# A change to a kernel

A Trainium2 kernel in raw Bass. Each change is traced through the code before it is run; then its result is given, and at the end why.

## The inputs

From the reference program:

~~~python
D_MODEL = 1024
BATCH = 1
SEQ = 512
DEPTH = 2
GRID_W = 64
CTX_LEN = 256
N_MIXERS = 2
BLK = 128
WINDOW = 128
ROPE_BASE = 10000.0
EPS = 1e-6
NEG_INF = -1e30
A_HEADS = 16
A_KV_HEADS = 4
A_GROUP = A_HEADS // A_KV_HEADS
A_HEAD_DIM = 64
A_WIDTH = A_HEADS * A_HEAD_DIM
A_KV_WIDTH = A_KV_HEADS * A_HEAD_DIM
A_IN = A_WIDTH + 2 * A_KV_WIDTH + A_WIDTH
B_HEADS = 16
B_NOPE = 64
B_ROPE = 32
B_V = 64
B_Q_RANK = 256
B_KV_RANK = 128
B_WIDTH = B_HEADS * B_V
B_IN = B_Q_RANK + B_KV_RANK + B_ROPE + B_WIDTH
CHUNK = 64
HEAD_DIM = 64
ROPE_THETA = 10000.0
A_Q_HEADS = (D_MODEL // 2) // HEAD_DIM
A_KV_HEADS_2 = A_Q_HEADS // 4
A_WINDOW = 128
A_PREV_CHUNKS = A_WINDOW // CHUNK
B_KEY_DIM = 128
B_VAL_DIM = 128
B_HEADS_2 = (D_MODEL // 2) // B_VAL_DIM
B_BLOCK = 32
C_HEADS = D_MODEL // HEAD_DIM
C_PREV_CHUNKS = 8
REL_CLIP = 128
D_FF = 2816
CONV_WIDTH = 3
A_Q_DIM = A_Q_HEADS * HEAD_DIM
A_KV_DIM = A_KV_HEADS_2 * HEAD_DIM
B_QK_DIM = B_HEADS_2 * B_KEY_DIM
ODD_IN = 3 * C_DIM
def setup_inputs(seed=0):
    out = dict(first_inputs(seed))
    for name, value in second_inputs(seed + 1).items():
        if name != "x":
            out[name + "_2"] = value
    return out
def setup_inputs(seed=0):
    import zlib
    import numpy as np
    out = dict(_drawn_inputs(seed))
    spreads = {}
    factors = {'norm_g_0': 4.621,
     'a_sinks_0': 8.0,
     'norm_g_1': 7.003,
     'b_q_norm_1': 8.0,
     'b_kv_norm_1': 4.59,
     'even_sinks_2': 8.0,
     'hgrn_norm_w_2': 3.477,
     'ffn_conv_b_2': 3.54}
    for name, (base, spread) in spreads.items():
        noise = np.random.default_rng([zlib.crc32(name.encode()), seed]).standard_normal(out[name].shape)
        drawn = base * np.exp(spread * noise) if base else spread * noise
        out[name] = __import__('jax').numpy.asarray(drawn.astype(out[name].dtype))
    for name, factor in factors.items():
        out[name] = (out[name] * factor).astype(out[name].dtype)
    return out
~~~

## The kernel

This version passes the check below. Parts that the changes do not touch are left out, as marked.

~~~python
from contextlib import ExitStack
import numpy as np
import concourse.bass as bass
from concourse import mybir
F32 = mybir.dt.float32
BF16 = mybir.dt.bfloat16
F32R = mybir.dt.float32r
U8 = mybir.dt.uint8
U32 = mybir.dt.uint32
ALU = mybir.AluOpType
ACT = mybir.ActivationFunctionType
AX_X = mybir.AxisListType.X
P = 128
D = 1024
KC = D // P
S = 512
# ... lines 17 to 20 left out
NEG = -1e30
# ... lines 22 to 44 left out
    def mark(self, *key):
        self.n += 1
        self.values[(self.name, key)] = self.n
        return self.sem, 1
# ... lines 49 to 53 left out
def build(nc, d, out, band_dram, values, final):
    ctx = ExitStack()
    with ctx:
        def sb(name, shape, dt=F32):
            return ctx.enter_context(nc.sbuf_tensor(name, shape, dt))
        def signal(name):
            return Signal(ctx.enter_context(nc.semaphore(name)), name, values, final)
        ps = ctx.enter_context(nc.psum_tensor("ps", [P, 8, 512], F32))
# ... lines 62 to 69 left out
        SQR = AR + 18688
# ... lines 71 to 78 left out
        ARENA = over("ARENA", AR, 18688)
# ... lines 80 to 82 left out
        BC = over("BC", SQR, 512)[:, :]
        OT = over("OT", SQR + 512, 512)[:, :]
# ... lines 85 to 89 left out
        def arena_r(name, offset, n, width=S):
            return over(name, AR + offset, n * width, F32R)[:, :].rearrange("p (k r) -> p k r", r=width)
        a_oh, a_ol = arena_r("a_oh", 0, 8, R), arena_r("a_ol", 10752, 8, R)
        e_oh = [arena_r("e_oh0", 0, 4), arena_r("e_oh1", 7680, 4)]
        e_ol = [arena_r("e_ol0", 9728, 4), arena_r("e_ol1", 11776, 4)]
        o_oh, o_ol = arena_r("o_oh", 0, 8), arena_r("o_ol", 4096, 8)
        PK = KC * R + 6 * S
        a_kh = over("a_kh", PK, 4 * R, F32R)[:, :].rearrange("p (j r) -> p j r", r=R)
        a_kl = arena_r("a_kl", 6144, 4, R)
        a_q2 = [arena_r("a_q2_0", 16896, 2, R),
                over("a_q2_1", SQR, 2 * R, F32R)[:, :].rearrange("p (h r) -> p h r", r=R)]
        e_kh = over("e_kh", PK, 2 * S, F32R)[:, :].rearrange("p (j r) -> p j r", r=S)
        e_kl = arena_r("e_kl", 2048, 2)
        e_q2 = [over(f"e_q2_{i}", PK + (2 + 2 * i) * S, 2 * S, F32R)[:, :].rearrange("p (h r) -> p h r", r=S)
                for i in range(2)]
        o_kh, o_kl, o_q2 = [over(f"o_{n}", PK + 2 * i * S, 2 * S, F32R)[:, :].rearrange("p (b r) -> p b r", r=S)
                            for i, n in enumerate(("kh", "kl", "q2"))]
        o_bh, o_bl = arena_r("o_bh", 13312, 2), arena_r("o_bl", 12288, 2)
        f_h, f_l = arena_r("f_h", 0, 10), arena_r("f_l", 5120, 10)
        ctx.enter_context(nc.sbuf_tensor("regions", [P, max(overlays)], F32))
        XC = sb("XC", [P, KC, R])
        raww = sb("raww", [P, RAW, SLOT])
        WH = sb("WH", [P, SPLIT, SLOT], F32R)
        with nc.sbuf_tensor("PT2", [P, 6 * S], F32) as t:
            PT = [PT0, PT1, t[:, :].rearrange("p (b q) -> p b q", q=S)]
        WL = sb("WL", [P, SPLIT, SLOT], F32R)
        COL = sb("COL", [P, 4 * P])
# ... lines 117 to 145 left out
        names = """grouped stat_made rinv_made split_hi split_lo statted vec_turned x_turned
            act_out dve_out pool_out squared rms_made diag_made h_made x_made
            scores_made turned pv_made max_made exp_made sink_made rcp_made
            pt_dve pt_act o_made spread_made bc_made gated summed act_step dve_step pool_step const_made""".split()
        sg = {n: signal(n) for n in names}
        (grouped, stat_made, rinv_made, split_hi, split_lo, statted, vec_turned, x_turned, act_out, dve_out,
         pool_out, squared, rms_made, diag_made, h_made, x_made, scores_made, turned,
         pv_made, max_made, exp_made, sink_made, rcp_made, pt_dve, pt_act, o_made,
         spread_made, bc_made, gated, summed,
# ... lines 155 to 161 left out
        band_in = [ctx.enter_context(nc.semaphore(f"band_in{i}")) for i in range(2)]
# ... lines 163 to 255 left out
        def claim(pe, b, *next_readers):
            for sgn, key in readers[b]:
                pe.wait_ge(*sgn[key])
            readers[b] = list(next_readers)
            return ps[:, b, :]
# ... lines 261 to 292 left out
        def summed_stat(pe, st, nt):
            claim(pe, 7, (rms_made, (st,)))
# ... lines 295 to 318 left out
        def norm_stat(pe, st, k, nk, nt, which):
            if k == 0:
                claim(pe, 7, (rms_made, (st,)))
# ... lines 322 to 326 left out
        def square_group(pe, st, g):
            if g == 0:
                claim(pe, lin_bank(("ss", st)), (act_out, ("ss", st)))
# ... lines 330 to 334 left out
        def late_stat(pe, st):
            claim(pe, 7, (rms_made, (st,)))
# ... lines 337 to 361 left out
        def late_low(dve, st, k, w):
            dve.wait_ge(*act_out["hh", st, k])
            nc.vector.scalar_tensor_tensor(HL[:, k, 0:S], XC[:, k, 0:S], col("norm_w_2", 8 * w + k),
                                           HH[:, k, 0:S].bitcast(F32), ALU.mult, ALU.subtract)\
                .then_inc(*h_made.mark(st, k))
        def late_recip(dve, st):
            dve.wait_ge(*rms_made[st])
            nc.vector.tensor_tensor(STAT[:, 2, 0:4], STAT[:, 0, 0:4], STAT[:, 0, 0:4], ALU.mult)\
# ... lines 370 to 375 left out
        def norm_recip(dve, st, nt):
            if st in ("s03", "s13"):
                dve.wait_ge(*statted[st, 7])
                nc.vector.scalar_tensor_tensor(STAT[:, 3, 0:nt], STAT[:, 2, 0:nt], EPS, ps[:, 7, 0:nt], ALU.mult, ALU.add)\
# ... lines 380 to 382 left out
        def norm_spread(pe, st, nt, *next_readers):
            pe.wait_ge(*diag_made[st])
            for a, n in [(0, min(nt, 4))] + ([(4, nt - 4)] if nt > 4 else []):
                b = lin_bank(("rinv", st, a))
                claim(pe, b, *next_readers)
# ... lines 388 to 394 left out
            tl = A["jobs"][r]["tiles"][i]
            n = 2 * (A["at"](r, i) % 2)
            return ps[:, n:n + 2, :].rearrange("p a b -> p (a b)")[:, tl["off"]:tl["off"] + tl["n"] * P]
        def att_scores(pe, A, r, i):
            job = A["jobs"][r]
            t = A["at"](r, i)
            n = 2 * (t % 2)
            for b in (n, n + 1):
                claim(pe, b, (exp_made, (A["name"], r, i)))
# ... lines 404 to 406 left out
            for c0, w, lhs, rhs in job["tiles"][i]["parts"]:
                c0 += job["tiles"][i]["off"]
# ... lines 409 to 413 left out
            ins.then_inc(*scores_made.mark(A["name"], r, i))
        def att_max(dve, A, r, i):
            job = A["jobs"][r]
            t = A["at"](r, i)
            nb = NB[:, r % 4, i:i + 1]
            dve.wait_ge(*scores_made[A["name"], r, i])
            if job["sink"] is None:
# ... lines 421 to 424 left out
            nc.vector.tensor_scalar(nb, MX[:, t % 4:t % 4 + 1], -A["scale"],
                                    NSINK[:, job["sink"]:job["sink"] + 1], ALU.mult, ALU.min)\
                .then_inc(*max_made.mark(A["name"], r, i))
        def att_exp(act, A, r, i):
            job = A["jobs"][r]
# ... lines 430 to 434 left out
            nc.scalar.activation(PB[:, t % 4, 0:job["tiles"][i]["n"] * P], score_span(A, r, i), ACT.Exp,
                                 bias=NB[:, r % 4, i:i + 1], scale=A["scale"], accum_out=SUM[:, r % 4, i:i + 1])\
                .then_inc(*exp_made.mark(A["name"], r, i))
            if job["sink"] is not None and i == job["nq"] - 1:
                nc.scalar.activation(ESK[:, r % 4, 0:i + 1], NB[:, r % 4, 0:i + 1], ACT.Exp,
                                     bias=SINK[:, job["sink"]:job["sink"] + 1])\
# ... lines 441 to 450 left out
        def att_spread(pe, A, r):
            key = ("bc", A["name"], r)
            b = t_bank(key)
            claim(pe, b, (bc_made, (A["name"], r)))
# ... lines 455 to 462 left out
        def att_spread_keep(act, A, r):
            act.wait_ge(*spread_made[A["name"], r])
            if r >= 2:
                act.wait_ge(*A["bc_free"](r - 2))
            w = A["jobs"][r]["nq"] * P
            nc.scalar.activation(A["bc"][:, 0:w], bank(("bc", A["name"], r))[:, 0:w], ACT.Copy)\
                .then_inc(*bc_made.mark(A["name"], r))
        def att_turn(pe, A, r, i):
            t = A["at"](r, i)
            pe.wait_ge(*exp_made[A["name"], r, i])
            for g, (first, blks, eng) in enumerate(A["jobs"][r]["tiles"][i]["lots"]):
                key = (A["name"], r, i, g)
                b = t_bank(("t",) + key)
                claim(pe, b, (pt_dve if eng == "dve" else pt_act, key))
# ... lines 477 to 481 left out
            for g, (first, blks, eng) in enumerate(A["jobs"][r]["tiles"][i]["lots"]):
# ... lines 483 to 491 left out
                src = bank(("t",) + key)[:, 0:len(blks) * P].rearrange("p (b q) -> p b q", q=P)
                if eng == "dve":
                    nc.vector.tensor_copy(dst, src).then_inc(*pt_dve.mark(*key))
                else:
                    nc.scalar.activation(dst, src, ACT.Copy).then_inc(*pt_act.mark(*key))
        def att_pv(pe, A, r, q0, q1):
            n = len(A["jobs"][r]["pv"])
            if q0 == 0:
                claim(pe, 7, (o_made, (A["name"], A["jobs"][r]["pair"])))
                for h in (r - 1, r):
                    for i in range(A["jobs"][h]["nq"]):
                        for g, (first, blks, eng) in enumerate(A["jobs"][h]["tiles"][i]["lots"]):
                            pe.wait_ge(*(pt_dve if eng == "dve" else pt_act)[A["name"], h, i, g])
            for q in range(q0, q1):
                for h in (r - 1, r):
                    blk, a, z, v = A["jobs"][h]["pv"][q]
                    p0 = HD * (h % 2)
# ... lines 509 to 559 left out
        def att_pool(pool, A):
            for t in range(A["steps"]):
                if t in A["spread_at"]:
                    q = A["spread_at"][t]
                    g = A["gate"](A["jobs"][q])
                    pool.wait_ge(*bc_made[A["name"], q])
                    nc.gpsimd.tensor_tensor(g, g, A["bc"][:, 0:g.shape[-1]], ALU.mult)\
                        .then_inc(*gated.mark(A["name"], q))
        def pair_q_high(act, A, m, hh):
            p0, q2 = HD * hh, A["q2"][m % 2]
            if m >= 2:
                n = A["per"] * (m - 1) - 1
                act.wait_ge(*scores_made[A["name"], n, A["jobs"][n]["nq"] - 1])
            nc.scalar.activation(q2[p0:p0 + HD, hh, :], A["q"][p0:p0 + HD, m, :], ACT.Copy)\
                .then_inc(*act_out.mark("q2", A["name"], m, hh))
        def pair_q_low(dve, A, m, hh):
            p0, q2 = HD * hh, A["q2"][m % 2]
            dve.wait_ge(*act_out["q2", A["name"], m, hh])
            nc.vector.tensor_tensor(q2[HD - p0:2 * HD - p0, hh, :], A["q"][p0:p0 + HD, m, :],
                                    q2[p0:p0 + HD, hh, :].bitcast(F32), ALU.subtract)\
# ... lines 580 to 582 left out
        def pair_k_low(dve, A, j):
            dve.wait_ge(*act_out["kh", A["name"], j])
            nc.vector.tensor_tensor(A["kl"][:, j, :], A["k"][:, j, :], A["kh"][:, j, :].bitcast(F32), ALU.subtract)\
# ... lines 586 to 613 left out
        def finish_att(A):
# ... lines 615 to 618 left out
            A["seq"] = [(r, i) for r, job in enumerate(jobs) for i in range(job["nq"])]
# ... lines 620 to 638 left out
        def rope_products(dve, key, src, cos, sin, n, swap, made=act_out):
# ... lines 640 to 642 left out
            nc.vector.tensor_tensor(TMP[0:kp, 3, 0:n], src, cos, ALU.mult).then_inc(*dve_out.mark("cosed", *key))
            dve.wait_ge(*dve_out[("swapped",) + key])
            nc.vector.tensor_tensor(TMP[0:kp, 2, 0:n], TMP[0:kp, 2, 0:n], sin, ALU.mult)\
# ... lines 646 to 679 left out
        o_band = part(12288, 1024).rearrange("p (b n) -> p b n", n=512)
# ... lines 681 to 687 left out
        LAT = [("lat", 0, S)]
        BOTH = [("lat", 0, S), ("ctx", S, C)]
        def tile(n, parts, lots, off=0):
            return {"n": n, "parts": parts, "lots": lots, "off": off}
        def a_jobs():
            jobs = []
            for m in range(8):
                for seg in ("lat", "ctx"):
                    for hh in range(2):
# ... lines 697 to 700 left out
                        if seg == "lat":
# ... lines 702 to 720 left out
                        jobs.append({"nq": len(tiles), "tiles": tiles, "pv": pv, "sink": 2 * m + hh, "p0": p0,
                                     "pair": (m, seg)})
            return jobs
        def two_parts(dve, hi, lo, src, done):
            chain(dve, dve_step, nc.vector.tensor_copy(hi, src))
            nc.vector.tensor_tensor(lo, src, hi.bitcast(F32), ALU.subtract).then_inc(*o_made.mark(*done))
        def a_gate(job):
            m, seg = job["pair"]
            return a_g[:, m, 0:S] if seg == "lat" else a_g[:, m, S:R]
        def a_keep(dve, job, r):
            m, seg = job["pair"]
            r0, nr = (0, S) if seg == "lat" else (S, C)
            g = a_gate(job)
            dve.wait_ge(*gated["A", r])
            chain(dve, dve_step, nc.vector.tensor_tensor(g, ps[:, 7, 0:nr], g, ALU.mult))
            two_parts(dve, a_oh[:, m, r0:r0 + nr], a_ol[:, m, r0:r0 + nr], g, ("A", (m, seg)))
        fill_at = {int(2.6 * f): f for f in range(len(fillers) + 1)}
        def a_fill_pe(pe, t):
# ... lines 739 to 741 left out
            if r and r % KC == 0:
                l, g, _ = fillers[r - KC]
                b = t_bank(("mods", l, g))
                claim(pe, b, (dve_out, ("mod", l, g)))
# ... lines 746 to 750 left out
            if r < len(fillers):
                key = ("ada",) + fillers[r]
                b = t_bank(key)
                claim(pe, b, (dve_out, ("mrow", r)))
# ... lines 755 to 786 left out
        ATT_A = pair_prep(finish_att({"name": "A", "jobs": a_jobs(), "scale": HD ** -0.5, "keep_o": a_keep,
# ... lines 788 to 791 left out
                                      "bc": BCA, "bc_free": lambda r: gated["A", r],
                                      "q": a_q, "k": a_k, "q2": a_q2, "kh": a_kh, "kl": a_kl}))
        def b_jobs():
            jobs = []
            for m in range(16):
# ... lines 797 to 804 left out
                jobs.append({"nq": NT, "tiles": tiles, "pv": pv, "sink": None, "p0": p0, "pair": (m // 2, "lat")})
            return jobs
        def b_gate(job):
            return b_g[:, job["pair"][0], :]
        def b_keep(dve, job, r):
            g = b_gate(job)
            dve.wait_ge(*gated["B", r])
            nc.vector.tensor_tensor(g, ps[:, 7, :], g, ALU.mult).then_inc(*o_made.mark("B", job["pair"]))
        def b_prep_pe(pe, m, i):
            if i == 0:
                b = t_bank(("bq", m))
                claim(pe, b, (act_out, ("raw", "bq", m)))
# ... lines 817 to 820 left out
            elif i < 3:
                a, n = ((0, S), (S, C))[i - 1]
                b = t_bank(("bk", m, a))
                claim(pe, b, (act_out, ("bk", m, a)))
                nc.tensor.matmul(ps[0:HD, b, 0:n], b_ukv[:, m * P:m * P + HD], b_ckv[:, a:a + n],
                                 start=True, stop=True).then_inc(*grouped.mark("bk", m, a))
        def b_prep_act(act, m, i):
# ... lines 828 to 833 left out
            elif i < 3:
                a, n = ((0, S), (S, C))[i - 1]
                act.wait_ge(*grouped["bk", m, a])
                if m >= 2:
                    act.wait_ge(*scores_made["B", m - 2, 3])
                nc.scalar.activation(b_k[0:HD, m % 2, a:a + n], bank(("bk", m, a))[0:HD, 0:n], ACT.Copy)\
                    .then_inc(*act_out.mark("bk", m, a))
        def b_prep_dve(dve, m, i):
            if i == 1:
                rope_products(dve, ("bq", m), b_raw[0:96, m % 2, :], ROPE[0:96, 0, :], ROPE[0:96, 1, :], S, swap8)
            elif i == 2:
                if m >= 2:
                    dve.wait_ge(*scores_made["B", m - 2, 3])
# ... lines 847 to 851 left out
        ATT_B = finish_att({"name": "B", "jobs": b_jobs(), "scale": 1.0, "keep_o": b_keep, "gate": b_gate,
                            "bc": BC, "bc_free": lambda r: gated["B", r],
                            "prep_pe": b_prep_pe, "prep_act": b_prep_act, "prep_dve": b_prep_dve,
                            "score_wait": b_wait})
        def e_jobs():
            jobs = []
            for m in range(4):
                for hh in range(2):
# ... lines 860 to 874 left out
                    jobs.append({"nq": NT, "tiles": tiles, "pv": pv, "sink": 16 + 2 * m + hh, "p0": p0,
                                 "pair": (m, "lat")})
            return jobs
        def scaled_parts(dve, name, job, r, hi, lo):
            dve.wait_ge(*bc_made[name, r])
            chain(dve, dve_step, nc.vector.tensor_tensor(OT, ps[:, 7, :], BC, ALU.mult))
            two_parts(dve, hi, lo, OT, (name, job["pair"]))
        def e_keep(dve, job, r):
            m = job["pair"][0]
            scaled_parts(dve, "E", job, r, e_oh[0][:, m, :], e_ol[0][:, m, :])
        ATT_E = pair_prep(finish_att({"name": "E", "jobs": e_jobs(), "scale": HD ** -0.5, "keep_o": e_keep,
                                      "per": 2, "bc": BC, "bc_free": lambda r: o_made["E", (r // 2, "lat")], "q": e_q, "k": e_k, "q2": e_q2, "kh": e_kh, "kl": e_kl}))
        def o_jobs():
            jobs = []
            for m in range(16):
                p0 = HD * (m % 2)
                tiles = []
                for i in range(NT):
                    w = (i + 1) * P
                    parts = [(0, w, o_q2[:, m % 2, i * P:(i + 1) * P], k[:, m % 2, 0:w]) for k in (o_kh, o_kl)]
                    parts += [(0, w, flip[:, :], b[:, m % 2, 512 - w:512]) for b in (o_bh, o_bl)]
                    tiles.append(tile(i + 1, parts, [(0, list(range(i + 1)), ("dve", "act")[i % 2])]))
                pv = [(b, b * P, S, o_v[:, b, m * HD:(m + 1) * HD]) for b in range(NT)]
                jobs.append({"nq": NT, "tiles": tiles, "pv": pv, "sink": None, "p0": p0, "pair": (m // 2, "lat")})
# ... lines 899 to 905 stand in the diff
            if i == 0:
                if m >= 2:
                    act.wait_ge(*scores_made["O", m - 2, 3])
                nc.scalar.activation(o_q2[p0:p0 + HD, m % 2, :], o_q[p0:p0 + HD, m // 2, :], ACT.Copy)
                ins = nc.scalar.activation(o_kh[p0:p0 + HD, m % 2, :], o_k[p0:p0 + HD, m // 2, :], ACT.Copy)
                ins.then_inc(*act_out.mark("oh", m))
# ... lines 912 to 914 left out
        def o_prep_dve(dve, m, i):
            p0 = HD * (m % 2)
            o0 = HD - p0
            if i == 1:
                dve.wait_ge(*act_out["oh", m])
                nc.vector.tensor_tensor(o_q2[o0:o0 + HD, m % 2, :], o_q[p0:p0 + HD, m // 2, :],
                                        o_q2[p0:p0 + HD, m % 2, :].bitcast(F32), ALU.subtract)
            if 0 < i < 3:
                at = (p0, o0)[i - 1]
                ins = nc.vector.tensor_tensor(o_kl[at:at + HD, m % 2, :], o_k[p0:p0 + HD, m // 2, :],
                                              o_kh[p0:p0 + HD, m % 2, :].bitcast(F32), ALU.subtract)
                if i == 2:
                    ins.then_inc(*dve_out.mark("ol", m))
        def o_wait(pe, r, i):
            if i == 0:
                pe.wait_ge(*pool_out["band low", r])
# ... lines 931 to 937 stand in the diff
        mrow0 = ARENA[:, 10240:10240 + 512]
        def sync_program(sp):
            for t in range(6):
                src = d["x"][0, t * P:(t + 1) * P, :] if t < 4 else d["ctx"][0, (t - 4) * P:(t - 3) * P, :]
                sp.dma_start(ARENA[:, t * D:(t + 1) * D], src).then_inc(rows_in, 16)
            sp.wait_ge(consts_in, 16 * values.get("nconst", 1))
# ... lines 944 to 958 left out
        def gpsimd_program(pool):
# ... lines 960 to 970 left out
            nc.gpsimd.tensor_copy(ext[:, 0:384], ext[:, 384:385].to_broadcast([16, 384]))\
                .then_inc(*pool_out.mark("ext"))
            pool.wait_ge(*pool_out["ext"])
# ... lines 974 to 992 left out
            pool.wait_ge(*o_made["E", (3, "lat")])
            for m in range(8):
                split_low(pool, split_keys[split_at["e_o", m] + 2])
                sum_squares(pool, "s01", m, S)
            split_low(pool, ("down", 0, 2, 0))
            for m in range(8):
                split_low(pool, split_keys[split_at["down", 0, 2, m] + 2])
                sum_squares(pool, "s03", m, S)
# ... lines 1001 to 1018 stand in the diff
            split_low(pool, ("down", 1, 2, 0))
            for m in range(8):
                split_low(pool, split_keys[min(split_at["down", 1, 2, m] + 2, len(split_keys) - 1)])
                sum_squares(pool, "s13", m, S)
        low_done = [0]
        def split_low(pool, key):
            while low_done[0] <= split_at[key]:
# ... lines 1026 to 1029 left out
                nc.gpsimd.tensor_tensor(lo, raw_slot(k), hi.bitcast(F32), ALU.subtract).then_inc(*split_lo.mark(k))
                low_done[0] += 1
        def band_row(m):
            return bass.AP(band_dram.tensor, band_dram.offset + m * 768 + 1, [[1, P], [1, 512]])
        def tensor_program(pe):
# ... lines 1035 to 1037 left out
            claim(pe, 7, (dve_out, ("cols",)))
# ... lines 1039 to 1043 left out
            for t in range(6):
                for hf in range(2):
                    b = lin_bank(("xt", t, hf))
                    claim(pe, b, (act_out if hf else dve_out, ("xt", t, hf)))
# ... lines 1048 to 1053 left out
            claim(pe, lin_bank("ada0"), (act_out, ("mrow0",)))
            for k in range(8):
# ... lines 1056 to 1062 left out
                if k == 0:
                    norm_stats(pe, "n0", 8, 6, 0)
                    norm_spread(pe, "n0", 6, (dve_out, ("scaled", "n0", 7)))
            claim(pe, 7, (dve_out, ("modcols",)))
# ... lines 1067 to 1073 left out
            norm_spread(pe, "n1", 6, (dve_out, ("scaled", "n1", 7)))
# ... lines 1075 to 1086 left out
            for t in range(NT):
                for hf in range(2):
                    b = lin_bank(("out", t, hf))
                    claim(pe, b, (act_out if hf else dve_out, ("out", t)))
# ... lines 1091 to 1097 left out
        def lin(pe, stage, key, m, h_, segs, *reader_of, ready=None, split=True):
# ... lines 1099 to 1104 left out
            for name, r0, nr in segs:
                gk = (stage, m, name)
                b = lin_bank(gk)
                claim(pe, b, *[f(m, name) for f in reader_of])
# ... lines 1109 to 1124 left out
        def lin_pair(pe, two, h_, segs, ready, st=None):
            outs = []
            for stage, key, m, reader_of in two:
                pe.wait_ge(*split_lo[key,])
                for name, r0, nr in segs:
                    b = lin_bank((stage, m, name))
                    claim(pe, b, reader_of(m, name))
# ... lines 1132 to 1144 left out
        def lin_rows(pe, stage, name, c, nn, tiles, reader):
            for t in tiles:
                claim(pe, lin_bank((stage, t)), reader(t))
# ... lines 1148 to 1163 left out
        def mixer_a_pe(pe):
            lin_pair(pe, [("ak", ("a_k", m), m,
                           lambda m, s: (act_out, ("raw", "ak", m)) if s == "lat" else (act_out, ("akc", m)))
                          for m in range(2)], h_at, BOTH, lambda k: h_made["n0", k])
            lin_rows(pe, "av", "a_v", 0, 256, range(6), lambda t: (act_out, ("av", t)))
            for m in range(8):
                lin(pe, "aq", ("a_q", m), m, h_at, BOTH,
                    lambda m, s: (act_out, ("raw", "aq", m)) if s == "lat" else (act_out, ("aqc", m)))
# ... lines 1172 to 1176 left out
            for m in range(8):
                lin(pe, "ao", ("a_o", m), m, lambda r0, nr: lambda k: (a_oh[:, k, r0:r0 + nr], a_ol[:, k, r0:r0 + nr]),
                    BOTH, lambda m, s: (x_made, ("ao", m, s)), ready=(lambda k: o_made["A", (k, "ctx")]) if m == 0 else None)
        def mixer_b_pe(pe):
# ... lines 1181 to 1197 left out
            for t in range(6):
                for hf in range(2):
                    b = lin_bank(("bv", t, hf))
                    claim(pe, b, (act_out if hf else dve_out, ("bv", t, hf)))
# ... lines 1202 to 1211 left out
            for m in range(8):
                lin(pe, "bo", ("b_o", m), m, lambda r0, nr: lambda k: b_g[:, k, r0:r0 + nr], LAT,
                    lambda m, s: (x_made, ("bo", m)), split=False,
                    ready=(lambda k: o_made["B", (k, "lat")]) if m == 0 else None)
        def even_pe(pe):
# ... lines 1217 to 1240 left out
            out_lin(pe, "eo", "e_o", mixed, "s01", lambda k: o_made["E", (k, "lat")] if k < 4 else o_made["hg", k - 4])
# ... lines 1242 to 1251 left out
        def hgrn_pe(pe):
            for n in range(4):
                b = lin_bank(("ket", n))
                claim(pe, b, (act_out, ("ket", n)))
# ... lines 1256 to 1260 left out
                claim(pe, b, (dve_out, ("gs", n)))
# ... lines 1262 to 1271 left out
                for q in range(4):
                    claim(pe, lin_bank(("gd", n, q)), (dve_out, ("st", n, 3)))
# ... lines 1274 to 1285 left out
                claim(pe, 7, (dve_out, ("go", n)))
# ... lines 1287 to 1300 left out
        def ffn_pe(pe, l):
            before, after = ("s02", "s03") if l == 0 else ("s12", "s13")
            for what, i in ffn_order():
# ... lines 1304 to 1317 left out
                for m in range(8):
# ... lines 1319 to 1322 left out
                    claim(pe, b, (dve_out, ("part", l, i, m)))
# ... lines 1324 to 1331 left out
        def odd_pe(pe):
# ... lines 1333 to 1340 left out
            for i in range(4):
                lin_rows(pe, f"ov{i}", "o_v", i, 256, range(4), lambda t: (dve_out, (f"ov{i}", t)))
            for m in range(8):
                lin(pe, "oq", ("o_q", m), m, h_at, LAT, lambda m, s: (dve_out, ("oq", m)))
            pe.wait_ge(*dve_out["oq", 7])
            pe.wait_ge(*dve_out["ov3", 3])
            att_pe(pe, ATT_O)
            out_lin(pe, "oo", "o_o", lambda r0, nr: lambda k: (o_oh[:, k, r0:r0 + nr], o_ol[:, k, r0:r0 + nr]), "s11",
                    lambda k: o_made["O", (k, "lat")])
        def copy_out(act, dst, key, done, func=ACT.Copy, scale=1.0, src=None):
            act.wait_ge(*grouped[key])
            nc.scalar.activation(dst, src if src is not None else bank(key)[:, 0:dst.shape[-1]], func, scale=scale)\
                .then_inc(*act_out.mark(*done))
        def scalar_program(act):
            nconst = [0]
            def load(dst, src):
                nconst[0] += 1
# ... lines 1358 to 1393 left out
            for m in range(2):
                copy_out(act, raw[m % 2], ("ak", m, "lat"), ("raw", "ak", m))
# ... lines 1396 to 1406 left out
            for m in range(8):
                act.wait_ge(*dve_out["roped", "aq", m - 2] if m >= 2 else dve_out["roped", "ak", m])
                copy_out(act, raw[m % 2], ("aq", m, "lat"), ("raw", "aq", m))
                copy_out(act, a_q[:, m, S:R], ("aq", m, "ctx"), ("aqc", m))
                ahead(act, ("a_q", m), 3)
            for m in range(8):
                copy_out(act, a_g[:, m, 0:S], ("ag", m, "lat"), ("ag", m, "lat"), ACT.Silu)
# ... lines 1414 to 1431 left out
            act.wait_ge(*grouped["kr", 0, "lat"])
            nc.scalar.activation(raw[0][96:P, :], bank(("kr", 0, "lat"))[96:P, :], ACT.Copy)\
                .then_inc(*act_out.mark("kr", "lat"))
# ... lines 1435 to 1439 left out
            for m in range(2):
                copy_out(act, b_cq[:, m, :], ("cq", m, "lat"), ("cq", m))
# ... lines 1442 to 1448 left out
            for m in range(8):
                copy_out(act, b_g[:, m, :], ("bg", m, "lat"), ("bg", m), ACT.Silu)
# ... lines 1451 to 1510 left out
            act.wait_ge(*pv_made["O", 15])
# ... lines 1512 to 1528 left out
        def high_parts(act, st, shift=None, l=None):
            for k in range(8):
                act.wait_ge(*dve_out["scaled", st, k])
# ... lines 1532 to 1559 left out
        def ffn_act(act, l):
# ... lines 1561 to 1568 left out
            def high(m):
# ... lines 1570 to 1573 left out
            for what, i in ffn_order():
                if what == "up":
                    ahead(act, ("up_u", l, i), 3)
                    gelu(i)
                    high(i)
# ... lines 1579 to 1585 left out
        def vector_program(dve):
# ... lines 1587 to 1600 left out
            nc.vector.tensor_scalar(NSINK[:, :], SINK[:, :], -1.0, None, ALU.mult).then_inc(*dve_out.mark("nsink"))
# ... lines 1602 to 1604 left out
            nc.vector.tensor_tensor(LB[:, 1, :], l0, LB[:, 0, :], ALU.subtract)
            nc.vector.tensor_tensor(LB[:, 2, :], l1, LB[:, 0, :], ALU.subtract).then_inc(*dve_out.mark("lbd"))
# ... lines 1607 to 1635 left out
            dve.wait_ge(*act_out["kr", "lat"])
            chain(dve, dve_step, nc.vector.stream_shuffle(TMP[96:P, 2, :], raw[0][96:P, :], swap8))
            nc.vector.tensor_tensor(TMP[96:P, 2, :], TMP[96:P, 2, :], ROPE[96:P, 1, :], ALU.mult)
            chain(dve, dve_step, nc.vector.tensor_tensor(TMP[96:P, 3, :], raw[0][96:P, :], ROPE[96:P, 0, :], ALU.mult))
# ... lines 1640 to 1643 left out
            for a, n in ((0, S), (S, C)):
                dve.wait_ge(*rinv_made["nkv", a // P])
                ins = nc.vector.scalar_tensor_tensor(b_ckv[:, a:a + n], b_ckv[:, a:a + n], col("b_kv_norm_1", 0),
                                                     bank(("rinv", "nkv", a // P))[:, 0:n], ALU.mult, ALU.mult)
# ... lines 1648 to 1651 left out
            for k in range(2):
                nc.vector.scalar_tensor_tensor(b_cq[:, k, :], b_cq[:, k, :], col("b_q_norm_1", k),
                                               bank(("rinv", "nq", 0)), ALU.mult, ALU.mult)\
# ... lines 1655 to 1664 left out
            for k in range(9):
                if k < 8:
                    nc.vector.scalar_tensor_tensor(XC[:, k, 0:S], XC[:, k, 0:S], col("final_g", k),
                                                   bank(("rinv", "nf", 0)), ALU.mult, ALU.mult)\
# ... lines 1669 to 1673 left out
            keep_y(dve, "s01", lambda m: ("eo", m, "lat"))
# ... lines 1675 to 1677 left out
            for m in range(8):
                late_scaled(dve, o_k[:, m, :], ("ok", m, "lat"), ("ok", m), "s10")
            for i in range(4):
                for t in range(4):
                    dve.wait_ge(*grouped[f"ov{i}", t])
                    nc.vector.tensor_scalar(o_v[:, t, i * 256:(i + 1) * 256], bank((f"ov{i}", t))[:, 0:256],
                                            STAT[:, 1, t:t + 1], None, ALU.mult)\
                        .then_inc(*dve_out.mark(f"ov{i}", t))
            for m in range(8):
                late_scaled(dve, o_q[:, m, :], ("oq", m, "lat"), ("oq", m), "s10", HD ** -0.5)
# ... lines 1688 to 1691 left out
            keep_y(dve, "s11", lambda m: ("oo", m, "lat"))
# ... lines 1693 to 1699 left out
        def residual(dve, st, segs, l):
            for m in range(8):
                for j, (s, r0, nr) in enumerate(segs):
                    dve.wait_ge(*grouped[st, m, s])
                    nc.vector.scalar_tensor_tensor(XC[:, m, r0:r0 + nr], bank((st, m, s))[:, 0:nr],
                                                   MODS[:, l, 16 + m, j:j + 1], XC[:, m, r0:r0 + nr], ALU.mult, ALU.add)\
                        .then_inc(*(x_made.mark(st, m, s) if len(segs) == 2 else x_made.mark(st, m)))
        def gains(dve, l):
            chain(dve, dve_step, nc.vector.tensor_scalar(GS[:, :, :], MODS[:, l, 8:16, :], 1.0, None, ALU.add))
            for j in range(2):
                ins = nc.vector.tensor_tensor(GS[:, :, j], GS[:, :, j],
                                              COL[:, VCOL[f"norm_g_{l}"]:VCOL[f"norm_g_{l}"] + 8], ALU.mult)
            ins.then_inc(*dve_out.mark("modb", l))
            dve.wait_ge(*dve_out["modb", l])
        def normed_parts(dve, st, l=None, w=None):
            dve.wait_ge(*rinv_made[st, 0 if l is None else 4])
            segs = LAT if l is None else BOTH
            for k in range(9):
                if k < 8:
                    if k >= 2:
                        dve.wait_ge(*h_made[st, k - 2])
                    for j, (s, r0, nr) in enumerate(segs):
                        gain = col("norm_w_2", 8 * w + k) if l is None else GS[:, k, j:j + 1]
                        ins = nc.vector.scalar_tensor_tensor(SQ[:, k % 2, r0:r0 + nr], XC[:, k, r0:r0 + nr], gain,
                                                             bank(("rinv", st, 4 * j))[:, 0:nr], ALU.mult, ALU.mult)
                    ins.then_inc(*dve_out.mark("scaled", st, k))
                if k >= 1:
                    q = k - 1
                    dve.wait_ge(*act_out["hh", st, q])
                    for j, (s, r0, nr) in enumerate(segs):
                        t, hi, lo = (b[:, i, r0:r0 + nr] for b, i in ((SQ, q % 2), (HH, q), (HL, q)))
                        if l is None:
                            ins = nc.vector.tensor_tensor(lo, t, hi.bitcast(F32), ALU.subtract)
                        else:
                            ins = nc.vector.scalar_tensor_tensor(lo, t, MODS[:, l, q, j:j + 1], hi.bitcast(F32),
                                                                 ALU.add, ALU.subtract)
# ... lines 1736 to 1740 left out
        def add_y(dve, st, w):
            dve.wait_ge(*rinv_made[st, 0])
            for k in range(9):
                if k < 8:
                    nc.vector.scalar_tensor_tensor(y_of[st][:, k, :], y_of[st][:, k, :], col("norm_w_2", 8 * w + k),
                                                   bank(("rinv", st, 0)), ALU.mult, ALU.mult)\
# ... lines 1747 to 1751 left out
        def post_norm(dve, st, w, nxt):
            norm_recip(dve, st, 4)
            dve.wait_ge(*rinv_made[st, 0])
            for k in range(10):
                if k < 8:
                    nc.vector.scalar_tensor_tensor(y_of[st][:, k, :], y_of[st][:, k, :], col("norm_w_2", 8 * w + k),
                                                   bank(("rinv", st, 0)), ALU.mult, ALU.mult)\
# ... lines 1759 to 1766 left out
        def late_scaled(dve, dst, key, done, st, by=None):
            dve.wait_ge(*grouped[key])
            dve.wait_ge(*act_out["r2", st])
            if by is None:
                ins = nc.vector.tensor_tensor(dst, bank(key), R2B, ALU.mult)
            else:
                ins = nc.vector.scalar_tensor_tensor(dst, bank(key), by, R2B, ALU.mult, ALU.mult)
            ins.then_inc(*dve_out.mark(*done))
        def even_dve(dve):
            dve.wait_ge(rope_in[2], 16)
            for m in range(4):
                late_scaled(dve, e_f[:, m, :], ("ef", m, "lat"), ("efr", m), "s00")
            late_scaled(dve, raw[0], ("ek", 0, "lat"), ("raw", "ek", 0), "s00")
# ... lines 1780 to 1782 left out
            for m in range(4):
                late_scaled(dve, raw[(m + 1) % 2], ("eq", m, "lat"), ("raw", "eq", m), "s00")
# ... lines 1785 to 1789 left out
            chain(dve, dve_step, nc.vector.tensor_tensor(LB[:, 4, :], LB[:, 1, :], LB[:, 3, :], ALU.mult))
            chain(dve, dve_step, nc.vector.tensor_scalar(LB[:, 5, :], LB[:, 4, :], -1.0, 1.0, ALU.mult, ALU.add))
            for n in range(4):
                dve.wait_ge(*act_out["ef", n])
                nc.vector.tensor_scalar(e_f[:, n, :], e_f[:, n, :], LB[:, 5, n:n + 1], LB[:, 4, n:n + 1],
                                        ALU.mult, ALU.add).then_inc(*dve_out.mark("f0", n))
                dve.wait_ge(*dve_out["f0", n])
                nc.vector.tensor_scalar(e_kk[:, n, :], e_f[:, n, :], -1.0, 1.0, ALU.mult, ALU.add)\
                    .then_inc(*dve_out.mark("f", n))
            for n in range(4):
                dve.wait_ge(*act_out["lf", n])
                nc.vector.tensor_tensor_scan(e_cum[:, n, :], scan_mask[:, :], e_f[:, n, :], 0.0, ALU.mult, ALU.add)\
# ... lines 1802 to 1804 left out
                nc.vector.tensor_tensor(e_f[:, n, :].rearrange("p (b l) -> p b l", l=32),
                                        cum[:, :, 31:32].to_broadcast([P, 16, 32]), cum, ALU.subtract)\
                    .then_inc(*dve_out.mark("lc", n))
            for n in range(4):
# ... lines 1809 to 1811 left out
                chain(dve, dve_step, nc.vector.tensor_tensor(e_qb[:, n, :], e_qb[:, n, :], R2B, ALU.mult))
                dve.wait_ge(*grouped["eqb", n, "lat"])
                nc.vector.tensor_tensor(e_qb[:, n, :], bank(("eqb", n, "lat")), e_qb[:, n, :], ALU.mult)\
                    .then_inc(*dve_out.mark("qd", n))
                dve.wait_ge(*act_out["elc", n])
                nc.vector.tensor_tensor(e_kd[:, n, :], e_kd[:, n, :], e_kk[:, n, :], ALU.mult)\
                    .then_inc(*dve_out.mark("kd", n))
                nc.vector.tensor_tensor(e_f[:, n, :], e_f[:, n, :], e_kk[:, n, :], ALU.mult)\
                    .then_inc(*dve_out.mark("ke", n))
            for m in range(4):
                late_scaled(dve, e_gb[:, m, :], ("egb", m, "lat"), ("egbr", m), "s00")
# ... lines 1823 to 1826 left out
        def hgrn_dve(dve):
            dve.wait_ge(*o_made["E", (3, "lat")])
# ... lines 1829 to 1852 left out
        def hgrn_gated(dve, n):
            dve.wait_ge(*rinv_made[f"g{n}", 0])
            nc.vector.scalar_tensor_tensor(g_rec, g_o, col("hgrn_norm_w_2", n), bank(("rinv", f"g{n}", 0)),
                                           ALU.mult, ALU.mult).then_inc(*dve_out.mark("hg_n", n))
            dve.wait_ge(*dve_out["hg_n", n])
            chain(dve, dve_step, nc.vector.tensor_tensor(g_rec, g_rec, e_gb[:, n, :], ALU.mult))
            two_parts(dve, e_oh[1][:, n, :], e_ol[1][:, n, :], g_rec, ("hg", n))
        def states(dve, n, t):
            dve.wait_ge(*grouped["gd", n])
            for b4 in range(4):
# ... lines 1863 to 1867 left out
                ins = nc.vector.scalar_tensor_tensor(g_st[:, b + 1, :], g_st[:, b, :], blk_decay[:, n, b:b + 1],
                                                     bank(("gd", n, b4))[:, t * P:(t + 1) * P], ALU.mult, ALU.add)
# ... lines 1870 to 1874 left out
        def ffn_dve(dve, l):
            cw, cb = f"conv_w{l}", "ffn_conv_b_2"
            y = y_of["s03" if l == 0 else "s13"]
            def conv(m):
# ... lines 1879 to 1887 left out
                nc.vector.scalar_tensor_tensor(c[:, 2:S], u[:, 0:S - 2], col(cw, m), c[:, 2:S],
                                               ALU.mult, ALU.add).then_inc(*dve_out.mark("conv", l, m))
            def gate(m):
                dve.wait_ge(*act_out["gelu", l, m])
                dve.wait_ge(*grouped[f"v{l}", m, "lat"])
                nc.vector.tensor_tensor(f_e[:, m % 2, :], bank((f"v{l}", m, "lat")), f_e[:, m % 2, :],
                                        ALU.mult).then_inc(*dve_out.mark("prod", l, m))
            def low(m):
                dve.wait_ge(*act_out["fh", l, m])
                nc.vector.tensor_tensor(f_l[:, m % 10, :], f_e[:, m % 2, :], f_h[:, m % 10, :].bitcast(F32),
                                        ALU.subtract).then_inc(*dve_out.mark("fa", l, m))
# ... lines 1899 to 1991 left out
def program(nc, arrays, values, final):
    d = {n: nc.dram_tensor(f"in_{n}", list(v.shape), F32, kind="ExternalInput").ap() for n, v in arrays.items()}
    out = nc.dram_tensor("out_0", [1, S, D], F32, kind="ExternalOutput").ap()
    band = nc.dram_tensor("bias_band", [16, 768], F32, kind="Internal").ap()
# ... lines 1996 to 2006 left out
~~~

## The check

Each version is built for the chip and then run in the instruction-level simulator with its race detector on. The run must end, and the outputs must be finite and agree with the reference within bounds. A version can fail by a data race, a semaphore race, a deadlock, NaN or inf, wrong values, a read of memory that it has not written, or a refusal by the build. The simulator fills memory that was never written with NaN and refuses most reads of bytes that still belong to an earlier tile. The race detector takes semaphore waits and drains, with what follows from them, as order. Queue order serves between TensorE's matmuls and transposes, except in the row-tile case below; on another engine it does not order a compute instruction's write after an earlier compute instruction's read, whatever the distance. It also counts as data races, when nothing orders them, two engines on one PSUM bank and 32-partition quadrant, reads included; two matmuls from different row tiles of one tiling mode into one bank and quadrant; and two Pool instructions in which different Q7 cores both read or both write the same 16 partitions, the cores being counted from each operand's start partition. A wait on an engine's compute instruction covers its earlier compute instructions. Most reads of SBUF or PSUM bytes last written under another tensor's name are refused, padding included.

## Change 1, to the kernel above

~~~diff
--- before.py
+++ after.py
@@ -899,7 +899,20 @@
             return jobs
         def o_keep(dve, job, r):
             m = job["pair"][0]
-            scaled_parts(dve, "O", job, r, o_oh[:, m, :], o_ol[:, m, :])
+            if m == 7:
+                dve.wait_ge(*o_made["O", (m - 1, "lat")])
+                scaled_parts(dve, "O", job, r, o_oh[:, m, :], o_ol[:, m, :])
+                return
+            dve.wait_ge(*bc_made["O", r])
+            if m:
+                dve.wait_ge(*o_made["O", (m - 1, "lat")])
+            nc.vector.tensor_tensor(OT[:, :], ps[:, 7, :], BC[:, :], ALU.mult).then_inc(*dve_out.mark("o scaled", m))
+        def o_parts_pool(pool, m):
+            pool.wait_ge(*dve_out["o scaled", m])
+            nc.gpsimd.tensor_copy(o_oh[:, m, :], OT[:, :]).then_inc(*pool_out.mark("o high", m))
+            pool.wait_ge(*pool_out["o high", m])
+            nc.gpsimd.tensor_tensor(o_ol[:, m, :], OT[:, :], o_oh[:, m, :].bitcast(F32), ALU.subtract)\
+                .then_inc(*o_made.mark("O", (m, "lat")))
         def o_prep_act(act, m, i):
             p0 = HD * (m % 2)
             o0 = HD - p0
@@ -931,7 +944,7 @@
                 pe.wait_ge(*act_out["oh2", r])
                 pe.wait_ge(*dve_out["ol", r])
         ATT_O = finish_att({"name": "O", "jobs": o_jobs(), "scale": 1.0, "keep_o": o_keep, "score_wait": o_wait,
-                            "bc": BC, "bc_free": lambda r: o_made["O", (r // 2, "lat")],
+                            "bc": BC, "bc_free": lambda r: dve_out["o scaled", r // 2],
                             "prep_act": o_prep_act, "prep_dve": o_prep_dve})
         def ada0(k):
             return ADA[:, k * 2 * D:(k + 1) * 2 * D] if k < 6 else part(6144 + (k - 6) * 2 * D, 2 * D)
@@ -1001,18 +1014,23 @@
             pool.wait_ge(ext_in, 32)
             split_low(pool, ("o_q", 7))
             pool.wait_ge(*split_lo[("o_q", 7),])
+            pool.dma_start(o_band[:, 0, :], band_row(0)).then_inc(band_in[0], 16)
             for m in range(16):
+                if m + 1 < 16:
+                    pool.dma_start(o_band[:, (m + 1) % 2, :], band_row(m + 1)).then_inc(band_in[(m + 1) % 2], 16)
+                pool.wait_ge(band_in[m % 2], 16 * (m // 2 + 1))
+                nc.gpsimd.memset(o_band[64:P, m % 2, 448:512], NEG).then_inc(*pool_out.mark("band", m))
+                if m >= 5 and m % 2:
+                    o_parts_pool(pool, (m - 5) // 2)
+                pool.wait_ge(*pool_out["band", m])
                 if m >= 2:
                     pool.wait_ge(*scores_made["O", m - 2, 3])
-                pool.dma_start(o_band[:, m % 2, :], band_row(m)).then_inc(band_in[m % 2], 16)
-                pool.wait_ge(band_in[m % 2], 16 * (m // 2 + 1))
-                nc.gpsimd.memset(o_band[64:P, m % 2, 448:512], NEG).then_inc(*pool_out.mark("band", m))
-                pool.wait_ge(*pool_out["band", m])
                 nc.gpsimd.tensor_copy(o_bh[:, m % 2, :], o_band[:, m % 2, :]).then_inc(*pool_out.mark("band high", m))
                 pool.wait_ge(*pool_out["band high", m])
                 nc.gpsimd.tensor_tensor(o_bl[:, m % 2, :], o_band[:, m % 2, :], o_bh[:, m % 2, :].bitcast(F32),
                                         ALU.subtract).then_inc(*pool_out.mark("band low", m))
                 pool.wait_ge(*pool_out["band low", m])
+            o_parts_pool(pool, 6)
             for m in range(8):
                 split_low(pool, split_keys[split_at["o_o", m] + 2])
                 sum_squares(pool, "s11", m, S)
~~~

### Trace

1. The hunks in order.
   - `o_keep`: for m = 7 a wait on `o_made["O", (6, "lat")]` and then the old `scaled_parts`. For m = 0..6 DVE only writes OT from `ps[:, 7, :]` and BC and marks `dve_out ("o scaled", m)`.
   - New `o_parts_pool`: Pool reads OT, writes `o_oh[:, m, :]` and `o_ol[:, m, :]`, marks `pool_out ("o high", m)` and `o_made ("O", (m, "lat"))`.
   - `ATT_O`: `bc_free` becomes `dve_out["o scaled", r // 2]`.
   - `gpsimd_program`: the band DMA runs one head ahead over the two slots of `o_band`, with semaphores `band_in[0]` and `band_in[1]`. The wait on `scores_made` moves after the memset. `o_parts_pool` is called at odd m from 5 and once more after the loop.

2. Band DMA. Before the loop band 0 goes to slot 0. At m = 0 band 1 goes to slot 1, then the wait is `band_in[0]` ≥ 16. At m = 1 band 2 goes to slot 0, whose last readers were `band high` 0 and `band low` 0. The trip m = 0 ends in `pool.wait_ge(*pool_out["band low", m])`, which covers both and the memset. At m = 7 band 8 goes to slot 0 and the wait is `band_in[1]` ≥ 64, from bands 1, 3, 5, 7. At m = 15 no DMA is issued and `band_in[1]` must reach 128, which eight DMAs give. Each semaphore has one DMA in flight, since band m + 1 uses the other one and band m - 1 was waited for. This closes.

3. `o_bh` and `o_bl` slots. Is the moved scores wait still ahead of the rewrite? `pool.wait_ge(*scores_made["O", m - 2, 3])` stands before the `band high` copy, and the memset touches only `o_band`. PE reads `o_bh`/`o_bl`, not `o_band`. This closes with that wait.

4. BC and OT reuse. BC for head r is rewritten after `bc_free(r - 2)`, so at most r = 15 asks for `("o scaled", 6)`, which is marked for m = 0..6. The DVE multiply is BC's only reader there. OT for pair m is rewritten after `dve.wait_ge(*o_made["O", (m - 1, "lat")])`, and Pool's subtract follows a wait on its own `o high`; a wait on the subtract covers the copy. Memory order in itself is sound. Pool reads only SBUF here, so the PSUM ban does not apply. The high part is written through an F32R name, and read back by bitcast, as DVE's `two_parts` did.

5. Trip order of Pool against DVE. DVE's pair 1 needs Pool's pair 0, made at Pool m = 5, which first passed scores of head 2 at m = 4. Pair 2 needs pair 1, made at m = 7, after scores of head 4. Pair 7 needs pair 6, after the loop. These distances look plausible as logic; the schedule of `finish_att` is left out.

6. The semaphore value behind `o_made`. The printed counter is `self.n += 1`, `self.values[(self.name, key)] = self.n`, `return self.sem, 1`. One number per mark, in the order in which the Python code traces the marks, and each mark adds 1. Such a number is a right wait threshold only if increments happen at run time in trace order. Before the change every printed `o_made` mark was on DVE: `two_parts` for A, E, O and hg, and `b_keep`. One engine's program order equals trace order. Now seven marks are traced in `gpsimd_program`, while the A, B, E, hg marks and O pair 7 are traced in `vector_program`. Does the order of tracing matter, given that the lines that launch the programs are left out? Both orders are worked next.

7. Pool traced before DVE (the order in which the functions are defined). O pairs 0..6 get values 1..7. DVE's marks then start at 8: `("A", (0, "lat"))` = 8, `("A", (0, "ctx"))` = 9, and so on. At run time the first increment is DVE's for A pair (0, lat), so the semaphore is 1. PE's `att_pv` at the next pair executes `claim(pe, 7, (o_made, ...))`, whose stored reader is `("A", (0, "lat"))`, so PE waits for `o_made` ≥ 8. Only DVE can raise it here, and its next mark, in `a_keep`, reads the next pair's `ps[:, 7, ...]`, which PE has not produced. Pool's seven increments lie in the O section, behind `pool.wait_ge(*o_made["E", (3, "lat")])` and much else. PE waits at 8 with the count at 1 for ever.

8. DVE traced before Pool. Let N be the number of `o_made` marks of A, B, E and hg. O pair 7 gets N + 1 and Pool's pairs 0..6 get N + 2 .. N + 8. Mixers before O run as before. At O, Pool's pair 0 raises the count to N + 1. DVE at pair 1 waits for `o_made["O", (0, "lat")]` = N + 2, and PE's bank 7 claim for pair 1 asks the same. Pool's next increment is pair 1, which waits for `dve_out ("o scaled", 1)`, the very instruction that DVE holds behind that wait. This is a cycle too, at count N + 1.

9. Could the left-out part of `Signal` keep a counter per engine? `mark` takes only a key, is given no engine, and increments one `self.n` and returns one `self.sem`. The two-pass `values` store records the same numbers, so a second pass does not reorder them. Nothing printed repairs the thresholds.

10. Could a semaphore race be met first? In case 7 the blocked wait lies in the first mixer, where only DVE increments `o_made`. In case 8 Pool's O increments come after all DVE ones by `o scaled`, and DVE's pair 7 would wait for pair 6. Within the executed prefix the increments are ordered, so the stall comes before any ambiguous count.

11. Weighing. Band prefetch, BC and OT reuse and operand legality close. The fault is the shared `o_made` counter, marked from two programs whose trace order differs from the run order; either possible order stalls on every schedule, most likely at the second bank 7 claim of attention A. The forecast is a deadlock.

Verdict before the run: it deadlocks (chance of passing: 6 in 100).

### Result

The version failed with a data race.

~~~text
RaceCondition: Single-core race (core 0)
READ(o_bl) without proper synchronization with prior op WRITE(ARENA) that updates band_in0 to 32, but this READ only waited on band_in0 >= 16. The prior op is SDMA packets on SWDGE queue 0 (qPoolDynamic) engines 0,1,2,3,4,5,6,7,8,9,10,11,12,13,14,15 (#9 on engine 0).
Prior Instruction I-20622 :  PL DMACopy wait:S[pool_out]>=4 out=[dt.float32@ARENA_set+12288:[[18688, 128], [1, 512]]] in=[dt.float32@bias_band_set+1537:[[1, 128], [1, 512]]] queue=qPoolDynamic mode=Copy oob_is_err=True cce_op=AluOpType.bypass single_packet=False ant_dge_precooked=False  update:S[band_in0]+=16
Current Instruction I-9879 :  PE Matmult out=[dt.float32@ps_set:[[4096, 128], [1, 128]]] in=[dt.float32r@o_bl_set+384:[[1024, 128], [1, 128]], dt.float32r@flip_set:[[128, 128], [1, 128]]] start_tensor_calc=False stop_tensor_calc=True tile_size=(128, 128) tile_position=(0, 0)  update:S[scores_made]++1
~~~

## Trying a fix

PE's READ(o_bl) is head 0's first score tile. The DMA raises band_in0 to 32 and reads offset 1537 = 2·768 + 1, so it is band 2, issued at m = 1. Its destination ARENA+12288 is `o_band` slot 0, and `o_bl` also starts at 12288: band low is made in place. The prefetch line overwrites `o_bl` before `scores_made` of the slot's last head. The wait must precede the DMA; placed after `band low`, it keeps the lookahead. Step 8's mixed `o_made` order is likely hidden behind this, so DVE alone must mark it and `pool_out` must report Pool's parts. The memset counts cores from partition 64, the parts copy from 0: both write partitions 64 to 127 with no wait that covers the memset between, so the `band` wait moves up.

~~~diff
--- before.py
+++ after.py
@@ -901,17 +901,17 @@
             m = job["pair"][0]
             if m == 7:
-                dve.wait_ge(*o_made["O", (m - 1, "lat")])
+                dve.wait_ge(*pool_out["o low", m - 1])
                 scaled_parts(dve, "O", job, r, o_oh[:, m, :], o_ol[:, m, :])
                 return
             dve.wait_ge(*bc_made["O", r])
             if m:
-                dve.wait_ge(*o_made["O", (m - 1, "lat")])
-            nc.vector.tensor_tensor(OT[:, :], ps[:, 7, :], BC[:, :], ALU.mult).then_inc(*dve_out.mark("o scaled", m))
+                dve.wait_ge(*pool_out["o low", m - 1])
+            nc.vector.tensor_tensor(OT[:, :], ps[:, 7, :], BC[:, :], ALU.mult).then_inc(*o_made.mark("O", (m, "lat")))
         def o_parts_pool(pool, m):
-            pool.wait_ge(*dve_out["o scaled", m])
+            pool.wait_ge(*o_made["O", (m, "lat")])
             nc.gpsimd.tensor_copy(o_oh[:, m, :], OT[:, :]).then_inc(*pool_out.mark("o high", m))
             pool.wait_ge(*pool_out["o high", m])
             nc.gpsimd.tensor_tensor(o_ol[:, m, :], OT[:, :], o_oh[:, m, :].bitcast(F32), ALU.subtract)\
-                .then_inc(*o_made.mark("O", (m, "lat")))
+                .then_inc(*pool_out.mark("o low", m))
         def o_prep_act(act, m, i):
             p0 = HD * (m % 2)
@@ -945,5 +945,5 @@
                 pe.wait_ge(*dve_out["ol", r])
         ATT_O = finish_att({"name": "O", "jobs": o_jobs(), "scale": 1.0, "keep_o": o_keep, "score_wait": o_wait,
-                            "bc": BC, "bc_free": lambda r: dve_out["o scaled", r // 2],
+                            "bc": BC, "bc_free": lambda r: o_made["O", (r // 2, "lat")],
                             "prep_act": o_prep_act, "prep_dve": o_prep_dve})
         def ada0(k):
@@ -1017,11 +1017,9 @@
             pool.dma_start(o_band[:, 0, :], band_row(0)).then_inc(band_in[0], 16)
             for m in range(16):
-                if m + 1 < 16:
-                    pool.dma_start(o_band[:, (m + 1) % 2, :], band_row(m + 1)).then_inc(band_in[(m + 1) % 2], 16)
                 pool.wait_ge(band_in[m % 2], 16 * (m // 2 + 1))
                 nc.gpsimd.memset(o_band[64:P, m % 2, 448:512], NEG).then_inc(*pool_out.mark("band", m))
+                pool.wait_ge(*pool_out["band", m])
                 if m >= 5 and m % 2:
                     o_parts_pool(pool, (m - 5) // 2)
-                pool.wait_ge(*pool_out["band", m])
                 if m >= 2:
                     pool.wait_ge(*scores_made["O", m - 2, 3])
@@ -1031,4 +1029,8 @@
                                         ALU.subtract).then_inc(*pool_out.mark("band low", m))
                 pool.wait_ge(*pool_out["band low", m])
+                if m + 1 < 16:
+                    if m:
+                        pool.wait_ge(*scores_made["O", m - 1, 3])
+                    pool.dma_start(o_band[:, (m + 1) % 2, :], band_row(m + 1)).then_inc(band_in[(m + 1) % 2], 16)
             o_parts_pool(pool, 6)
             for m in range(8):
@@ -1365,5 +1367,5 @@
             att_pe(pe, ATT_O)
             out_lin(pe, "oo", "o_o", lambda r0, nr: lambda k: (o_oh[:, k, r0:r0 + nr], o_ol[:, k, r0:r0 + nr]), "s11",
-                    lambda k: o_made["O", (k, "lat")])
+                    lambda k: pool_out["o low", k] if k < 7 else o_made["O", (k, "lat")])
         def copy_out(act, dst, key, done, func=ACT.Copy, scale=1.0, src=None):
             act.wait_ge(*grouped[key])
~~~

Band m + 1 now lands only after head m - 1's scores, so neither DMA nor memset meets a live `o_bl`. `o_made` rises on DVE alone, and PE waits for Pool's parts through `pool_out`. DVE's pair p waits for Pool trip 2p + 3, which first needs scores of head 2p + 1; these precede that pair's PV. The left-out schedule may still put scores of head 2p + 3 before pair p - 1 is kept, and a left-out reader may rely on the old `o_made`. A pass is likelier than not. Chance of passing: 80 in 100.

The patched version passed the check.

The pass confirms the patch as a whole; no chip ran it. It cures the race: while `o_bl` shares `o_band`'s bytes, slot reuse needs the scores wait ahead of the DMA. "it keeps the lookahead" is false. Band m + 1 now waits for `band low` m and head m - 1's scores, the same order as before the change, and nothing stands between its issue and the `band_in` wait of the next trip. The band prefetch is thus taken back whole, and only the move of the parts to Pool remains of the change. The kept `scores_made["O", m - 2, 3]` wait is redundant. No run tested the `o_made` or `band` hunks alone. Memset and parts copy write different bytes, but the Pool rule goes by partitions and asks for the moved `band` wait all the same. "DVE's pair p waits for Pool trip 2p + 3" holds only for pairs 1 to 6.

## Why change 1 failed

The deciding rule is the check's: a compute instruction's read and a DMA write of the same bytes need an order that follows from semaphore waits or drains. Before the change, `pool.wait_ge(*scores_made["O", m - 2, 3])` stood ahead of the DMA for band m, so PE had finished with the slot. A chip can be harmed too: the Trainium skill's overview calls unsynchronised access to the same memory a real hazard. PE could take raw band values as low parts.

The trace in hindsight. Step 3 went wrong: "PE reads `o_bh`/`o_bl`, not `o_band`" took two names for two memories. Step 2 fails for the same reason: it counted only Pool's `band high` and `band low` as the slot's last readers and closed. Step 4's "Memory order in itself is sound" also says too much: the changed code has no wait that covers the memset between it and the parts copy, in which different Q7 cores write partitions 64 to 127.

Step 7's order is refuted, since the run reached O's scores. Under the printed single counter, that leaves the DVE marks numbered first. Step 10 weighed only a semaphore race against the stall. Step 11 then let the band prefetch close, named attention A as the likeliest place and forecast a deadlock, but the data race at head 0 needs no `o_made` mark of O.

Step 8's cycle survives on the printed code, not run: pair 7 takes N + 1, pair 0 N + 2, while Pool's first increment gives only N + 1. The patched version does not have it: DVE makes all of O's `o_made` marks, and Pool marks pairs 0 to 6 as `o low` on `pool_out`, on which DVE and the output product wait.

To carry over. When a DMA is issued earlier than a wait that used to precede it, compare the arena offsets of every overlaid name on its destination, and check that the removed order did not protect another engine's access under one of those names.
